# A change to a kernel

A Trainium2 kernel in Tile. Each change is traced through the code before it is run; then its result is given, and at the end why.

## The reference

~~~python
import math
import jax, jax.numpy as jnp
from jax import lax
import numpy as np
D_MODEL = 1024
BATCH = 1
SEQ = 2048
DEPTH = 1
DEC_BATCH = 8
DEC_SEQ = 1
PAST_LEN = 16384
PAGE_SIZE = 128
MIX_W = D_MODEL
GROUP_W = MIX_W // 2
RET_HEADS = 4
RET_DK = GROUP_W // RET_HEADS
RET_DV = GROUP_W // RET_HEADS
HG_HEADS = 4
HG_DK = GROUP_W // HG_HEADS
HG_DV = GROUP_W // HG_HEADS
N_IN_COLS = 8 * GROUP_W
CHUNK = 64
ROPE_BASE = 10000.0
NORM_EPS = 1e-6
kernel_name = "retention_hgrn2_parallel_heads_step"
def rmsnorm(x, g):
    xf = x.astype(jnp.float32)
    y = xf * lax.rsqrt(jnp.mean(xf * xf, axis=-1, keepdims=True) + NORM_EPS)
    return (y * g.astype(jnp.float32)).astype(x.dtype)
def head_rmsnorm(o, g):
    B, L, H, dv = o.shape
    y = o * lax.rsqrt(jnp.mean(o * o, axis=-1, keepdims=True) + NORM_EPS)
    return y.reshape(B, L, H * dv) * g.astype(jnp.float32)
def rotary(x, pos):
    half = x.shape[-1] // 2
    freqs = 1.0 / (ROPE_BASE ** (jnp.arange(half, dtype=jnp.float32) / half))
    ang = pos[:, None] * freqs[None, :]
    c = jnp.cos(ang)[None, :, None, :]
    s = jnp.sin(ang)[None, :, None, :]
    x1, x2 = x[..., :half], x[..., half:]
    return jnp.concatenate([x1 * c - x2 * s, x1 * s + x2 * c], axis=-1)
def chunked_decay_recurrence(q, k, v, logf, s0):
    B, L, H, DK = q.shape
    DV = v.shape[-1]
    C = math.gcd(L, CHUNK)
    n = L // C
    def to_chunks(a):
        return a.astype(jnp.float32).reshape(B, n, C, H, a.shape[-1]).transpose(1, 0, 3, 2, 4)
    qs, ks, vs, gs = to_chunks(q), to_chunks(k), to_chunks(v), to_chunks(logf)
    mask = jnp.tril(jnp.ones((C, C), dtype=bool))[:, :, None]
    scalar_decay = logf.shape[-1] == 1
    def step(S, inp):
        qc, kc, vc, gc = inp
        b = jnp.cumsum(gc, axis=2)
        o_inter = jnp.einsum('bhtd,bhdv->bhtv', qc * jnp.exp(b), S)
        diff = b[:, :, :, None, :] - b[:, :, None, :, :]
        decay = jnp.exp(jnp.where(mask, diff, -jnp.inf))
        if scalar_decay:
            A = jnp.einsum('bhtd,bhsd->bhts', qc, kc) * decay[..., 0]
        else:
            A = jnp.einsum('bhtd,bhsd,bhtsd->bhts', qc, kc, decay)
        o = o_inter + jnp.einsum('bhts,bhsv->bhtv', A, vc)
        bC = b[:, :, -1:, :]
        S_new = jnp.exp(bC[:, :, 0, :])[..., None] * S + jnp.einsum(
            'bhsd,bhsv->bhdv', kc * jnp.exp(bC - b), vc)
        return S_new, o
    S, o = lax.scan(step, s0.astype(jnp.float32), (qs, ks, vs, gs))
    o = o.transpose(1, 0, 3, 2, 4).reshape(B, L, H, DV)
    return o, S
def mixer_layer(x, pos, s_ret, s_hg, norm_g, w_in, ret_g, hg_g, lb, w_out):
    B, L, _ = x.shape
    h = rmsnorm(x, norm_g)
    p = (h @ w_in).astype(jnp.float32)
    rq, rk, rv, rg, hq, hf, hi, hgate = jnp.split(p, 8, axis=-1)
    rq = rotary(rq.reshape(B, L, RET_HEADS, RET_DK), pos)
    rk = rotary(rk.reshape(B, L, RET_HEADS, RET_DK), pos) * (RET_DK ** -0.5)
    rv = rv.reshape(B, L, RET_HEADS, RET_DV)
    log_gamma = jnp.log1p(-jnp.exp2(-5.0 - jnp.arange(RET_HEADS, dtype=jnp.float32)))
    log_gamma = jnp.broadcast_to(log_gamma[None, None, :, None], (B, L, RET_HEADS, 1))
    o_ret, s_ret_new = chunked_decay_recurrence(rq, rk, rv, log_gamma, s_ret)
    o_ret = head_rmsnorm(o_ret, ret_g) * jax.nn.silu(rg)
    lbf = lb.astype(jnp.float32)
    logf = jnp.logaddexp(jnp.log(lbf), jnp.log1p(-lbf) + jax.nn.log_sigmoid(hf))
    kin = (1.0 - lbf) * jax.nn.sigmoid(-hf)
    hq_act = jax.nn.silu(hq)
    o_hg, s_hg_new = chunked_decay_recurrence(
        hq_act.reshape(B, L, HG_HEADS, HG_DK), kin.reshape(B, L, HG_HEADS, HG_DK),
        hi.reshape(B, L, HG_HEADS, HG_DV), logf.reshape(B, L, HG_HEADS, HG_DK), s_hg)
    o_hg = head_rmsnorm(o_hg, hg_g) * jax.nn.silu(hgate)
    o_cat = jnp.concatenate([o_ret, o_hg], axis=-1).astype(x.dtype)
    y = x + o_cat @ w_out
    return y, s_ret_new.astype(s_ret.dtype), s_hg_new.astype(s_hg.dtype)
def setup_inputs(seed: int = 0) -> dict:
    key = jax.random.key(seed)
    ks = jax.random.split(key, 12)
    f32 = jnp.float32
    return {
        "x_prompt": jax.random.normal(ks[0], (BATCH, SEQ, D_MODEL), f32),
        "x_sample": jax.random.normal(ks[1], (DEC_BATCH, DEC_SEQ, D_MODEL), f32),
        "state_ret": 0.3 * jax.random.normal(ks[2], (DEPTH, DEC_BATCH, RET_HEADS, RET_DK, RET_DV), f32),
        "state_hgrn": 0.3 * jax.random.normal(ks[3], (DEPTH, DEC_BATCH, HG_HEADS, HG_DK, HG_DV), f32),
        "norm_g": 1.0 + 0.01 * jax.random.normal(ks[4], (DEPTH, D_MODEL), f32),
        "w_in": jax.random.normal(ks[5], (DEPTH, D_MODEL, N_IN_COLS), f32) * D_MODEL ** -0.5,
        "ret_norm_g": 1.0 + 0.01 * jax.random.normal(ks[6], (DEPTH, GROUP_W), f32),
        "hg_norm_g": 1.0 + 0.01 * jax.random.normal(ks[7], (DEPTH, GROUP_W), f32),
        "hg_lb": 0.5 * jax.random.normal(ks[8], (DEPTH + 1, GROUP_W), f32),
        "w_out": jax.random.normal(ks[9], (DEPTH, 2 * GROUP_W, D_MODEL), f32) * (2 * GROUP_W) ** -0.5 * 0.5,
        "final_norm_g": 1.0 + 0.01 * jax.random.normal(ks[10], (D_MODEL,), f32),
    }
def reference(x_prompt, x_sample, state_ret, state_hgrn, norm_g, w_in, ret_norm_g, hg_norm_g,
              hg_lb, w_out, final_norm_g):
    Bp, Lp, _ = x_prompt.shape
    Bs, Ls, _ = x_sample.shape
    pos_prompt = jnp.arange(Lp, dtype=jnp.float32)
    pos_sample = PAST_LEN + jnp.arange(Ls, dtype=jnp.float32)
    lb_all = jnp.cumsum(jax.nn.softmax(hg_lb.astype(jnp.float32), axis=0), axis=0)
    hp, hs = x_prompt, x_sample
    rp_list, hp_list, rs_list, hs_list = [], [], [], []
    for l in range(DEPTH):
        zero_ret = jnp.zeros((Bp, RET_HEADS, RET_DK, RET_DV), state_ret.dtype)
        zero_hg = jnp.zeros((Bp, HG_HEADS, HG_DK, HG_DV), state_hgrn.dtype)
        hp, r_p, g_p = mixer_layer(hp, pos_prompt, zero_ret, zero_hg, norm_g[l], w_in[l],
                                   ret_norm_g[l], hg_norm_g[l], lb_all[l], w_out[l])
        hs, r_s, g_s = mixer_layer(hs, pos_sample, state_ret[l], state_hgrn[l], norm_g[l], w_in[l],
                                   ret_norm_g[l], hg_norm_g[l], lb_all[l], w_out[l])
        rp_list.append(r_p); hp_list.append(g_p); rs_list.append(r_s); hs_list.append(g_s)
    y_prompt = rmsnorm(hp, final_norm_g)
    y_sample = rmsnorm(hs, final_norm_g)
    new_ret_prompt = jnp.stack(rp_list, axis=0)
    new_hgrn_prompt = jnp.stack(hp_list, axis=0)
    new_ret_sample = jnp.stack(rs_list, axis=0)
    new_hgrn_sample = jnp.stack(hs_list, axis=0)
    return (y_prompt, y_sample, new_ret_prompt, new_hgrn_prompt, new_ret_sample, new_hgrn_sample)
_drawn_inputs = setup_inputs
def setup_inputs(seed=0):
    import zlib
    import numpy as np
    out = dict(_drawn_inputs(seed))
    spreads = {}
    factors = {'norm_g': 11.37, 'ret_norm_g': 63.413, 'hg_norm_g': 62.221, 'final_norm_g': 33.311}
    for name, (base, spread) in spreads.items():
        noise = np.random.default_rng([zlib.crc32(name.encode()), seed]).standard_normal(out[name].shape)
        drawn = base * np.exp(spread * noise) if base else spread * noise
        out[name] = __import__('jax').numpy.asarray(drawn.astype(out[name].dtype))
    for name, factor in factors.items():
        out[name] = (out[name] * factor).astype(out[name].dtype)
    return out
~~~

## The kernel

This version passes the check below. Parts that the changes do not touch are left out, as marked.

~~~python
from contextlib import ExitStack
import numpy as np
import concourse.bass as bass
import concourse.tile as tile
from concourse import mybir
from concourse._compat import with_exitstack
from concourse.masks import make_identity
F32 = mybir.dt.float32
F32R = mybir.dt.float32r
U8 = mybir.dt.uint8
AF = mybir.ActivationFunctionType
ALU = mybir.AluOpType
PSUM = bass.MemoryType.PSUM
DRAM = bass.MemoryType.DRAM
P = 128
D = 1024
KT = D // P
T = 2048
HALF = T // 2
NB = 8
NH = 4
CH = HALF // P
GW = 512
EPS = 1e-6
KSCALE = P ** -0.5
GAMMA = [1.0 - 2.0 ** (-5 - h) for h in range(NH)]
# ... lines 27 to 34 left out
def step_kernel(ctx, tc, a, out):
    nc = tc.nc
    pe, act, dve, pool, sp = nc.tensor, nc.scalar, nc.vector, nc.gpsimd, nc.sync
    const = ctx.enter_context(tc.tile_pool(name="const", bufs=1))
    sm = ctx.enter_context(tc.tile_pool(name="sm", bufs=2))
    xp = ctx.enter_context(tc.tile_pool(name="xp", bufs=1))
    wp = ctx.enter_context(tc.tile_pool(name="wp", bufs=3))
    rawp = ctx.enter_context(tc.tile_pool(name="rawp", bufs=6))
    ps_pj = ctx.enter_context(tc.tile_pool(name="ps_pj", bufs=2, space=PSUM))
    ps_lv = ctx.enter_context(tc.tile_pool(name="ps_lv", bufs=2, space=PSUM))
    ps_o = ctx.enter_context(tc.tile_pool(name="ps_o", bufs=2, space=PSUM))
    ps_tr = ctx.enter_context(tc.tile_pool(name="ps_tr", bufs=2, space=PSUM))
    dr = ctx.enter_context(tc.tile_pool(name="dr", bufs=1, space=DRAM))
    o_dram = dr.tile([8, P, T], F32, tag="o_dram", name="o_dram")
    d_dram = dr.tile([8, NB, P], F32, tag="d_dram", name="d_dram")
    vd_dram = dr.tile([2, NB, GW], F32, tag="vd_dram", name="vd_dram")
    vg_dram = [
        [[dr.tile([CH, P, GW], F32, tag=f"{x}{n}{ty}", name=f"{x}{n}{ty}") for ty in range(2)] for n in range(2)]
        for x in ("v_dram", "qg_dram", "kg_dram")
    ]
    qt_dram = dr.tile([2 * CH, P, GW], F32, tag="qt_dram", name="qt_dram")
    dg_dram = dr.tile([8, NB, P], F32, tag="dg_dram", name="dg_dram")
    a_dram = [dr.tile([P, KT, 2 * P], F32, tag=f"a_dram{p}", name=f"a_dram{p}") for p in range(8)]
    s_dram = [dr.tile([2, P, 2, 4, P], F32, tag=f"s_dram{p}", name=f"s_dram{p}") for p in range(8)]
    w_sums_dram = [
        {op: dr.tile([P, 4, GW], F32, tag=f"ws{n}{op}", name=f"ws{n}{op}") for op in ("T1", "T2", "T3", "T4")}
# ... lines 61 to 76 left out
    sp.dma_start(g_in, a["norm_g"])
# ... lines 78 to 84 left out
    lbd = const.tile([P, NH], F32, name="lbd")
    lb = const.tile([P, NH], F32, name="lb")
    lb1 = const.tile([P, NH], F32, name="lb1")
# ... lines 88 to 92 left out
    def rsqrt_mean(dst, src, n, eps):
        pool.tensor_scalar(dst, src, 1.0 / n, eps, op0=ALU.mult, op1=ALU.add)
        pool.tensor_tensor(dst, dst, mhalf[: dst.shape[0], : dst.shape[1]], op=ALU.pow)
    def hi_lo(h, l, src):
        act.activation(h, src, AF.Copy)
        dve.tensor_tensor(l, src, h.bitcast(F32), op=ALU.subtract)
    def split(r, name):
        h = wp.tile([P, D], F32R, tag="wh", name=name + "h")
        l = wp.tile([P, D], F32R, tag="wl", name=name + "l")
        hi_lo(h, l, r)
        return h, l
    def behind(f):
        last = {}
        for i in reversed(nc.cur_bb.bb.instructions):
            if i.engine in (dve.engine, act.engine, sp.engine) and i.engine not in last:
                last[i.engine] = i
                if len(last) == 3:
                    break
        with ExitStack() as es:
            for i in last.values():
                es.enter_context(tc.issue_after(i))
# ... lines 114 to 133 stand in the diff
    def x_alloc(blk):
        pl = x0p[0] if blk % 2 else xp
        x_cur[blk] = tuple(pl.tile([P, KT, 528], F32R, tag=f"x{t}{1 - blk % 2}", name=f"x{t}{blk}") for t in "hl")
    def x_load(blk, kp):
        r = rawp.tile([P, 2, 512], F32, tag="raw", name=f"xr{blk}{kp}")
        for j in range(2):
            sp.dma_start(
                r[:, :, j * 256 : j * 256 + 256], a_dram[2 * blk + j][:, 2 * kp : 2 * kp + 2]
            )
        return r
    def x_split(blk, kp, r):
        xh, xl = x_cur[blk]
        kk = slice(2 * kp, 2 * kp + 2)
        hi_lo(xh[:, kk, :512], xl[:, kk, :512], r)
    V_ORDER = [4, 5, 6, 7, 2, 3, 0, 1]
    TOK = V_ORDER + [1, 2, 4, 5, 3, 6, 7, 0] + list(range(8))
# ... lines 150 to 155 stand in the diff
    a21 = [[abp.tile([P, 4, P], F32R, tag=f"z{t}{n}", name=f"a21{t}{n}") for t in "hl"] for n in range(2)]
    side = [xp.tile([P, KT, 528], F32R, tag=f"x{t}1", name=f"wv_{t}") for t in "hl"]
    Bop = {}
    for n, op in enumerate(("B21", "B11")):
        Bop[op] = [
            t.rearrange("p k n -> p (k n)")[:, n * 2048 : n * 2048 + 2048].rearrange("p (k n) -> p k n", k=4)
# ... lines 162 to 168 stand in the diff
            return [t[k // 2][:, k % 2] for t in b12]
        return [t[:, k] for t in Bop[op]]
    bank_n = [0]
    def bank(shape, name, at=None):
        if at is not None:
            return ((ps_pj, ps_lv)[at]).tile(shape, F32, tag=("pj", "lv")[at], name=name)
        pl, tag = ((ps_pj, "pj"), (ps_lv, "lv"), (ps_o, "o"), (ps_tr, "tr"))[(0, 1, 2, 0, 1, 2, 3)[bank_n[0] % 7]]
        bank_n[0] += 1
        return pl.tile(shape, F32, tag=tag, name=name)
    xr = {}
    def tok_load(i):
        p = TOK[i]
        xr[i] = [rawp.tile([P, 4, 2 * P], F32, tag="raw", name=f"xr{i}{j}") for j in range(2)]
        for j, r in enumerate(xr[i]):
            src = a_dram[p] if spooled(i) else a["x_t"][p]
            sp.dma_start(r, src[:, 4 * j : 4 * j + 4])
        if spooled(i):
            sraw[i] = [rawp.tile([P, 2, 4, P], F32, tag="raw", name=f"S{n}_{i}") for n in range(2)]
            for n, r in enumerate(sraw[i]):
                sp.dma_start(r, s_dram[p][n])
# ... lines 189 to 194 left out
    def stats(i):
        p = V_ORDER[i]
        ms = sm.tile([P, 4], F32, tag="ms", name=f"ms{p}")
        for j in range(2):
            c = 2 * p + j
            for h in range(2):
                r = vq.tile([P, GW], F32, tag="xn", name=f"xn{c}{h}", bufs=2)
                sp.dma_start(r, a["x_prompt"][0, c * P : (c + 1) * P, h * GW : (h + 1) * GW])
                act.activation(r, r, AF.Square, accum_out=ms[:, 2 * h + j : 2 * h + j + 1])
        pool.tensor_tensor(ms[:, 0:2], ms[:, 0:2], ms[:, 2:4], op=ALU.add)
        rsqrt_mean(rs_all[:, 2 * p : 2 * p + 2], ms[:, 0:2], D, EPS)
    spread_to = {}
    dgs = {}
    def spread_dg(i):
        t = vq.tile([P, GW], F32, tag="rk", name=f"dg{i}")
        dgs[i] = [t[:, :P], t[:, P : 2 * P]]
        for dg, c in zip(dgs[i], (2 * TOK[i], 2 * TOK[i] + 1)):
            dve.tensor_scalar(dg, ident, rs_all[:, c : c + 1], None, op0=ALU.mult)
    def spread(i):
# ... lines 214 to 216 left out
        dst = vq.tile([P, GW], F32, tag="rq", name=f"rb{i}")[:, :256]
        act.activation(dst, pt.rearrange("p a b -> p (a b)"), AF.Copy)
        spread_to[i] = dst
    sop = {}
    def tok_ops(i):
        r0, r1 = xr[i]
        for j, r in enumerate((r0, r1)):
            if not spooled(i):
                for k in range(4):
                    kk = 4 * j + k
                    dve.scalar_tensor_tensor(
                        r[:, k], r[:, k], g_in[:, kk : kk + 1], spread_to[i], op0=ALU.mult, op1=ALU.mult
# ... lines 229 to 233 left out
            if not spooled(i):
                sp.dma_start(a_dram[TOK[i]][:, kk], r)
# ... lines 236 to 238 left out
        ta, tb = (rawp.tile([P, 2, 4, P], F32, tag="raw", name=f"S{n}_{i}") for n in range(2))
        s2, s3, s1, s4 = ta[:, 0], ta[:, 1], tb[:, 0], tb[:, 1]
        dve.tensor_tensor(s1, a21, a22, op=ALU.add)
# ... lines 242 to 245 left out
        for n, t in enumerate(sraw[i]):
            sp.dma_start(s_dram[TOK[i]][n], t)
    sraw = {}
    def s_split(i, m):
        hl = split(sraw[i][m].rearrange("p s k t -> p (s k t)"), f"s{i}{m}")
        for n, op in enumerate((("S2", "S3"), ("S1", "S4"))[m]):
            sop[i, op] = [
                x[:, n * 512 : n * 512 + 512].rearrange("p (k t) -> p k t", k=4) for x in hl
# ... lines 254 to 260 left out
    def v_out(n, c, ty, src):
        half, cc = divmod(c, CH)
        sp.dma_start(vg_dram[n][half][ty][cc], src)
# ... lines 264 to 271 left out
    def turn(dst, src, cs, name):
        x = src.rearrange("p (h two d) -> p h two d", two=2, d=64)
        y = dst.rearrange("p (h two d) -> p h two d", two=2, d=64)
        t1, t2 = (vq.tile([P, GW], F32, tag="xn", name=f"t{n}{name}", bufs=2) for n in range(2))
# ... lines 276 to 281 left out
        dve.tensor_tensor(
            t1[:np_].rearrange("p (h d) -> p h d", d=64), src.rearrange("p (h d) -> p h d", d=64), c, op=ALU.mult
        )
        dve.tensor_tensor(u[:np_, :, 1], x[:, :, 0], sn, op=ALU.mult)
        dve.scalar_tensor_tensor(u[:np_, :, 0], x[:, :, 1], -1.0, sn, op0=ALU.mult, op1=ALU.mult)
        dve.tensor_tensor(dst, t1[:np_], t2[:np_], op=ALU.add)
    def rot_load(i):
        rot[i] = vq.tile([P, 2, P], F32, tag="rot", name=f"rot{i}")
        sp.dma_start(rot[i], a["rot"][TOK[i]])
    rot = {}
    def v_pair(i, after):
        n_set = i // N_V
        ca = 2 * TOK[i]
        box, banks = {}, {}
        def keep(tag, ps):
            box[tag] = vq.tile([P, GW], F32, tag="u2" if tag == "u2" else "s1", name=f"{tag}_{i}")
            act.activation(box[tag], ps, AF.Copy)
        def emit(c, ty, ps, plus):
            key = n_set == 2 and ty == 0
            if key:
                pl, tag = (abp, "zh0") if c % 2 else (vq, "rk")
                o = pl.tile([P, GW], F32, tag=tag, name=f"rk{c}")
                rk[c] = o
            else:
                o = vq.tile([P, GW], F32, tag="vo", name=f"vo{i}{c}{ty}", bufs=3)
            src = o if plus else ps
            if plus == "p5":
                act.activation(o, ps, AF.Copy)
                dve.tensor_tensor(o, o, box[plus], op=ALU.add)
            elif plus:
                dve.tensor_tensor(o, ps, box[plus], op=ALU.add)
            elif not n_set:
                act.activation(o, ps, AF.Copy)
            if n_set and ty:
                sg = box[plus] if plus else o
# ... lines 317 to 320 left out
            if n_set == 1 and ty == 0:
                q_wait.append((c, o))
# ... lines 323 to 351 left out
    def q_flip():
        c, o = q_wait.pop()
# ... lines 354 to 413 left out
    def wg_decode_out(n):
# ... lines 415 to 419 left out
        sg = vq.tile([NB, GW], F32, tag="rg", name=f"gds{n}")
        act.activation(sg, u, AF.Sigmoid)
        dve.tensor_tensor(u, u, sg, op=ALU.mult)
# ... lines 423 to 436 left out
    def wg_fetch(m, op):
        wg_raw[op] = []
        g_sums = w_sums_dram[m]
        if op not in g_sums:
            k0, c0 = 4 * (int(op[1]) - 1), GW * (int(op[2]) - 1)
# ... lines 442 to 493 left out
    def plain_out(i, c, ty, ps):
        cc = 2 * V_ORDER[i] + c
        o = vq.tile([P, GW], F32, tag="vo", name=f"vp{cc}{ty}", bufs=3)
        act.activation(o, ps, AF.Copy, scale=rs_all[:, cc : cc + 1])
# ... lines 498 to 516 left out
    sp.dma_start(pk, a["pack"])
    dve.tensor_tensor(xs, xs, g_in.unsqueeze(2).to_broadcast([P, KT, NB]), op=ALU.mult)
# ... lines 519 to 566 left out
    act.activation(lb, lbd, AF.Sigmoid)
    act.activation(lb1, lbd, AF.Sigmoid, scale=-1.0)
# ... lines 569 to 575 left out
    heads = [slice(h * P, (h + 1) * P) for h in range(NH)]
    def r_load(c, x):
        rb_of[c, x] = vq.tile([P, GW], F32, tag="r" + x, name=f"r{x}{c}")
        src = qt_dram[c] if x == "q" else vg_dram["vg".index(x)][c // CH]["vg".index(x)][c % CH]
        sp.dma_start(rb_of[c, x], src)
    def r_flip(c):
        pt = ps_tr.tile([P, 4, P], F32, tag="tr", name=f"pkt{c}")
        for h, cc in enumerate(heads):
            pe.transpose(pt[:, h], rk[c][:, cc], ident)
        act.activation(zz["kT"], pt.rearrange("p a b -> p (a b)"), AF.Copy)
        for h, cc in enumerate(heads):
            act.activation(rk[c][:, cc], rk[c][:, cc], AF.Copy, scale=gkd[:, h : h + 1])
    def r_score(c):
        pa = ps_o.tile([P, 4, P], F32, tag="o", name=f"par{c}")
        for h, cc in enumerate(heads):
            pe.matmul(pa[:, h], zz["kT"][:, cc], rb_of[c, "q"][:, cc], start=True, stop=True)
        for h, cc in enumerate(heads):
            dve.scalar_tensor_tensor(zz["rA"][:, cc], pa[:, h], gk[:, h : h + 1], causal, op0=ALU.mult, op1=ALU.mult)
    def r_update(c):
        pu = ps_o.tile([P, 4, P], F32, tag="o", name=f"pur{c}")
        for h, cc in enumerate(heads):
            pe.matmul(pu[:, h], rk[c][:, cc], rb_of[c, "v"][:, cc], start=True, stop=True)
        rb_of[c, "u"] = pu
    def r_out(c):
        po = ps_o.tile([P, 4, P], F32, tag="o", name=f"por{c}")
        for h, cc in enumerate(heads):
            pe.matmul(po[:, h], zz["rA"][:, cc], rb_of[c, "v"][:, cc], start=True, stop=c == 0)
            if c:
                pe.matmul(po[:, h], rb_of[c, "q"][:, cc], zz["rS"][:, cc], start=False, stop=True)
        pu = rb_of[c, "u"]
        for h, cc in enumerate(heads):
            if c:
                dve.scalar_tensor_tensor(zz["rS"][:, cc], zz["rS"][:, cc], GAMMA[h] ** P, pu[:, h], op0=ALU.mult, op1=ALU.add)
            else:
                dve.tensor_copy(zz["rS"][:, cc], pu[:, h])
        o = vq.tile([P, GW], F32, tag="vo", name=f"obr{c}", bufs=3)
        ms = sm.tile([P, 4], F32, tag="oms", name=f"omr{c}")
        for h, cc in enumerate(heads):
            act.activation(o[:, cc], po[:, h], AF.Square, scale=P ** -0.5, accum_out=ms[:, h : h + 1])
        pool.tensor_tensor(ms, ms, epsg, op=ALU.add)
        pool.tensor_tensor(ms, ms, mhalf[:, :4], op=ALU.pow)
        for h, cc in enumerate(heads):
            dve.scalar_tensor_tensor(
                o[:, cc], po[:, h], ms[:, h : h + 1], rb_of[c, "g"][:, cc], op0=ALU.mult, op1=ALU.mult
            )
        rb_of[c, "o"] = o
    def r_turn(c):
        o = rb_of[c, "o"]
        pt = ps_tr.tile([P, 4, P], F32, tag="tr", name=f"potr{c}")
        for h, cc in enumerate(heads):
            pe.transpose(pt[:, h], o[:, cc], ident)
        for h, cc in enumerate(heads):
            act.activation(o[:, cc], pt[:, h], AF.Copy, scale=ng[:, h : h + 1])
        pool.dma_start(
            o_dram[:NH, :, c * P : (c + 1) * P].rearrange("h d t -> d h t"), o.rearrange("p (h t) -> p h t", t=P)
        )
    def r_last():
        sf = vq.tile([P, GW], F32, tag="vo", name="sf", bufs=3)
        for h, cc in enumerate(heads):
            dve.tensor_scalar(sf[:, cc], zz["rS"][:, cc], 1.0 / GAMMA[h], None, op0=ALU.mult)
        pool.dma_start(
            out["new_ret_prompt"][0, 0].rearrange("h d v -> d h v"), sf.rearrange("p (h v) -> p h v", v=P)
        )
    def r_steps(p):
        ca, cb = 2 * p, 2 * p - 1
        cb = min(cb, 2 * N_V - 1)
        at = {}
        def put(n, *f):
# ... lines 644 to 659 stand in the diff
        return at
    n_tok = len(TOK)
    SPLIT_AT = 3
    for i in range(2, n_tok):
        after = {n: [] for n in range(7)}
        m, j = i // N_V + 1, i % N_V
        if N_V <= i < 2 * N_V:
            after[2.5] = [q_flip]
        if N_V < i <= 2 * N_V:
            after.setdefault(0.5 if i < 2 * N_V else 2, []).append(q_flip)
        if i in (N_V, 2 * N_V):
# ... lines 671 to 700 left out
        if m < 3:
# ... lines 702 to 704 left out
            if j == 7:
                after[0] += [lambda m=m: wg_decode_out(m)]
                for n, (_, op, _) in enumerate(CHAIN):
                    after[n] = [lambda m=m, op=op: wg_fetch(m, op)] + after[n]
        if i >= N_V - 1 and j in (7, 0) and i < n_tok - 1:
            for n, (_, op, _) in enumerate(CHAIN):
                if (n + SPLIT_AT) // 7 == (j + 1) % N_V:
                    after[(n + SPLIT_AT) % 7] += [lambda op=op: behind(lambda: wg_split(op))]
        if i == n_tok - 1:
            after[0] += [w_load]
            after[1] += [lambda: x_alloc(0), lambda: x_raw.update({(0, kp): x_load(0, kp) for kp in range(4)})]
            for kp in range(4):
                after[3 + kp] += [lambda kp=kp: behind(lambda: x_split(0, kp, x_raw[0, kp]))]
            after[4] += [w_load]
        v_pair(i, after)
    ectx = ExitStack()
    rctx = ExitStack()
    pools = {}
# ... lines 723 to 730 stand in the diff
        pools["S"] = [up.tile([P, P], F32, tag=f"S{u}", name=f"S{u}") for u in range(NH)]
    SEGS = {
        0: [(0, 512, 0, 0), (512, 256, 1, 0), (768, 264, 1, 256)],
        1: [(0, 512, 2, 0), (512, 512, 3, 0)],
    }
    def seg_steps(w, half, seg, name, evac):
        t0, n, blk, b0 = seg
        box = {}
        def step(part):
            if part == 0:
                box["ps"] = ps_pj.tile([P, n], F32, tag="pj", name=f"pj{name}_{t0}")
# ... lines 742 to 753 left out
    def w_load_ahead():
        while len(w_ready) < min(w_used[0] + AHEAD, len(want)):
            w_load()
    def sub_steps(half, j, name, evac, seg_list=None):
        box = []
        def w():
            if not box:
                box.append(w_next(j))
            return box[0]
        return [seg_steps(w, half, seg, name, evac) for seg in SEGS[half]]
    def values(n, half, ty, h, g):
        v = pools["vp"].tile([P, 4, P], F32, tag="v", name=f"v{n}{half}{ty}{h}{g}")
        sp.dma_start(v, vg_dram[n][half][ty][4 * g : 4 * g + 4, :, h * P : (h + 1) * P].rearrange("c t d -> t c d"))
        return v
    def hgrn_proj(half, h):
        name = f"h{half}{h}"
        u = {}
        def alloc():
            if not u:
                for x, n, b in (("f", HALF + NB, 1), ("k", HALF + NB, 2), ("q", HALF + NB, 1), ("qt", HALF, 2)):
                    u[x] = pools["ep"].tile([P, n], F32, tag=f"u{x}", name=f"{x}{name}", bufs=b)
            return u
        def evac_f(t0, n, ps):
            f, k = alloc()["f"], u["k"]
            tt = slice(t0, t0 + n)
            xr = pools["tp"].tile([P, 512], F32, tag="tmp", name=f"fx{name}{t0}")
# ... lines 780 to 789 stand in the diff
            sg = pools["tp"].tile([P, 512], F32, tag="tmp", name=f"qs{name}{t0}")
            act.activation(sg[:, :n], ps, AF.Sigmoid)
            dve.tensor_tensor(q[:, tt], ps, sg[:, :n], op=ALU.mult)
            m = min(t0 + n, HALF)
            dve.tensor_tensor(qt[:, t0:m], q[:, t0:m], f[:, t0:m], op=ALU.mult)
        steps = [
            sub_steps(half, HF * NH + h, "f" + name, evac_f),
            sub_steps(half, HQ * NH + h, "q" + name, evac_q),
        ]
        return u, steps
    def tail_steps(half, hd, acol, qcol, vcol, kT, decay, old, eps, gcol, name, ksb, ns):
        st = pools["up"].tile([P, ns, P], F32, tag=f"st{ns}", name=f"st{name}")
        ob = {}
        def kt(g):
# ... lines 804 to 807 left out
            ksb[g] = pools["tp"].tile([P, 4, P], F32, tag="ks", name=f"ks{name}{g}", bufs=2)
            act.activation(ksb[g], pt, AF.Copy)
        def uu(g):
# ... lines 811 to 813 left out
            for j in range(4):
                c = 4 * g + j
                dst = st[:, c % ns] if c < CH - 1 else pools["S"][hd - NH]
                src = old if c == 0 else st[:, (c - 1) % ns]
                if src is None:
                    dve.tensor_copy(dst, pu[:, j])
                else:
                    dve.scalar_tensor_tensor(dst, src, decay(c), pu[:, j], op0=ALU.mult, op1=ALU.add)
        def oo(g):
# ... lines 823 to 830 left out
            for j in range(4):
                jk = pools["tp"].tile([P, P], F32, tag="jk", name=f"jk{name}{g}{j}", bufs=1)
# ... lines 833 to 835 left out
            ob[g] = pools["tp"].tile([P, 4, P], F32, tag="ob", name=f"ob{name}{g}", bufs=2)
            for j in range(4):
                dve.scalar_tensor_tensor(
                    ob[g][:, j], po[:, j], rs[:, j : j + 1], gcol(4 * g + j), op0=ALU.mult, op1=ALU.mult
                )
        def tr(g):
# ... lines 842 to 844 left out
            ot = pools["tp"].tile([P, 512], F32, tag="ot", name=f"ot{name}{g}", bufs=2)
            act.activation(ot, pt.rearrange("p a b -> p (a b)"), AF.Copy, scale=ng[:, hd : hd + 1])
# ... lines 847 to 849 left out
        return dict(k0=lambda: kt(0), k1=lambda: kt(1), u0=lambda: uu(0), u1=lambda: uu(1),
                    o0=lambda: oo(0), o1=lambda: oo(1), t0=lambda: tr(0), t1=lambda: tr(1))
    def joined(*fs):
        def run():
            for f in fs:
                f()
        return run
    def keep_state(half, hd, name):
# ... lines 858 to 860 left out
        dve.tensor_copy(old, pools["S"][hd - NH])
        return old
    def hgrn_rec(half, h, u):
        name = f"h{half}{h}"
        hd = NH + h
        f, k, q, qt = u["f"], u["k"], u["q"], u["qt"]
        A = pools["A"]
        box = {}
        vcol, gcol = (lambda c, n=n: box[n, c // 4][:, c % 4] for n in "vg")
        def load():
# ... lines 871 to 882 left out
        def products():
            box["fp"] = pools["ep"].tile([P, HALF], F32, tag="fp", name=f"fp{name}")
            for li in range(len(LEVELS)):
                two = spans(li).rearrange("p (n two) -> p n two", two=2)
                dve.tensor_tensor(spans(li + 1), two[:, :, 0], two[:, :, 1], op=ALU.mult)
        def update(li):
# ... lines 889 to 892 left out
            dve.tensor_tensor(
                kv[:, :, 0, :], kv[:, :, 0, :], two[:, :, 1:2].to_broadcast([P, nb, b]), op=ALU.mult
            )
            dve.tensor_tensor(
                qv[:, :, 1, :], qv[:, :, 1, :], two[:, :, 0:1].to_broadcast([P, nb, b]), op=ALU.mult
            )
        def keep(li):
            b = LEVELS[li]
            ss = pools["ep"].tile([P, 3 * 512], F32, tag="kept", name=f"kept{name}{li}")
            act.activation(ss[:, 512:], k[:, :HALF], AF.Copy)
            act.activation(
                ss[:, :512].rearrange("p (n b) -> p n b", b=b), views(b)[0][:, :, 1, :], AF.Copy
# ... lines 905 to 907 left out
        def small(dst, li, ss=None):
            b = LEVELS[li]
            m = 32 // (2 * b)
            for c in range(CH):
                for i in range(4):
# ... lines 913 to 920 left out
                    pe.matmul(dst[32 * i : 32 * i + 32, c], kk, qq, start=True, stop=True)
        def put(src, li):
            b = LEVELS[li]
            m = 32 // (2 * b)
            mk = lmask[:, li * 16 : (li + 1) * 16].rearrange("p (n b) -> p n b", b=b)
            dve.copy_predicated(
                box["Ab"].rearrange("p c (n two b) -> p c n two b", two=2, b=b)[:, :, :, 1, :],
                mk.unsqueeze(1).to_broadcast([P, CH, m, b]),
                src.rearrange("p c (n b) -> p c n b", b=b),
            )
        def scores0():
            box["Ab"] = pools["up"].tile([P, CH, 32], F32, tag="Ab", name=f"Ab{name}")
# ... lines 933 to 941 left out
            dve.tensor_tensor(
                box["Ab"], pd, id32.unsqueeze(1).to_broadcast([P, CH, 32]), op=ALU.mult
            )
            put(p0, 0)
            keep(1)
        def scores(li):
            pl = ps_lv.tile([P, 2, CH, 16], F32, tag="lv", name=f"pl{name}{li}")
            small(pl[:, 0], li, box["kept"])
            small(pl[:, 1], li + 1)
            update(li + 1)
            put(pl[:, 0], li)
            put(pl[:, 1], li + 1)
            keep(li + 2)
        def scores3():
# ... lines 956 to 971 left out
            for i in (0, 64):
                act.activation(A[i : i + 32, :, i + 32 : i + 64], p5[i : i + 32], AF.Copy)
            act.activation(A[0:64, :, 64:128], p6, AF.Copy)
            for i in range(4):
                pp = slice(32 * i, 32 * i + 32)
                act.activation(A[pp, :, pp], box["Ab"][pp], AF.Copy)
        old = keep_state(half, hd, name)
        t = tail_steps(
            half, hd, lambda c: A[:, c], lambda c: qt[:, c * P : (c + 1) * P], vcol, k,
            lambda c: spans(7)[:, c : c + 1], old, EPS, gcol, name, {}, CH,
        )
# ... lines 983 to 990 stand in the diff
        return steps
    def collect(h, u):
        for dst, key in ((dq, "q"), (dk, "k"), (df, "f")):
            dve.tensor_copy(dst[:, NH + h], u[key][:, HALF:])
    t_dram = {
        (x, n): dr.tile([P, 2, 4, GW], F32, tag=f"t{x}{n}", name=f"t_dram{x}{n}") for x in "hl" for n in range(2)
    }
    traw = {}
    def t_load_raw(k):
        traw[k] = [rawp.tile([P, 2, GW], F32, tag="raw", name=f"wot{k}{n}") for n in range(3)]
        for n in range(2):
            sp.dma_start(
# ... lines 1003 to 1014 left out
    def t_spool(k, n):
        ra, rb, t = traw[k]
        for x, y in zip("hl", split((t, ra)[n].rearrange("p a b -> p (a b)"), f"wos{k}{n}")):
            pool.dma_start(t_dram[x, n][:, :, k], y.bitcast(F32).rearrange("p (a b) -> p a b", a=2))
    dec = {}
    def d_load(hd):
        ty, h = divmod(hd, NH)
        S = rawp.tile([P, NB, P], F32, tag="raw", name=f"dS{hd}")
        vb = rawp.tile([P, NB, P], F32, tag="raw", name=f"dv{hd}")
        sp.dma_start(S, (a["state_ret"], a["state_hgrn"])[ty][0, :, h].rearrange("b d v -> d b v"))
        sp.dma_start(vb, vd_dram[ty, :, h * P : (h + 1) * P].partition_broadcast(P))
        dec["l", hd] = (S, vb)
    def d_mul(hd, n):
        ty, h = divmod(hd, NH)
        S, vb = dec["l", hd]
        if n == 0:
            kd = dk[:, hd].unsqueeze(2).to_broadcast([P, NB, P])
            dve.tensor_tensor(vb, vb, kd, op=ALU.mult)
        elif ty == 1:
            fd = df[:, hd].unsqueeze(2).to_broadcast([P, NB, P])
            dve.tensor_tensor(S, S, fd, op=ALU.mult)
    def d_add(hd):
        ty, h = divmod(hd, NH)
        S, vb = dec["l", hd]
        if ty == 0:
            dve.scalar_tensor_tensor(S, S, GAMMA[h], vb, op0=ALU.mult, op1=ALU.add)
        else:
            dve.tensor_tensor(S, S, vb, op=ALU.add)
        if hd == 0:
            dec["q"] = pools["up"].tile([P, 8, 32], F32, tag="dqp", name="dqp")
            dve.tensor_copy(dec["q"][:, :, 8:32], zero.unsqueeze(1).to_broadcast([P, 8, 24]))
            dve.tensor_copy(dec["q"][:, :, 0:8], dq)
    def d_mm(hd):
        S, vb = dec["l", hd]
        ty, h = divmod(hd, NH)
        sp.dma_start(out[("new_ret_sample", "new_hgrn_sample")[ty]][0, :, h].rearrange("b d v -> d b v"), S)
        e = pools["tp"].tile([P, 512], F32, tag="tmp", name=f"de{hd}")
        pt = ps_o.tile([P, 256], F32, tag="o", name=f"pd{hd}")
        four(pt, dec["q"][:, hd], S.rearrange("p b d -> p (b d)"), True, True)
        act.activation(e[:, :256], pt, AF.Copy)
# ... lines 1055 to 1069 left out
    def d_rs():
        dve.scalar_tensor_tensor(dec["o"], dec["o"], dec["ms"], dec["g"], op0=ALU.mult, op1=ALU.mult)
    def d_tr():
        pt = ps_tr.tile([P, 8 * NB], F32, tag="tr", name="pdt")
        pe.transpose(pt, dec["o"], ident[: 8 * NB, : 8 * NB])
        dve.tensor_tensor(
            dq, pt.rearrange("p (u b) -> p u b", b=NB), ng.unsqueeze(2).to_broadcast([P, 8, NB]), op=ALU.mult
        )
    wd = {}
    def wd_load(k):
        wd[k] = rawp.tile([P, D], F32, tag="raw", name=f"wd{k}")
        before = next(i for i in reversed(nc.cur_bb.bb.instructions) if i.engine == sp.engine)
        with tc.issue_after(before):
            sp.dma_start(wd[k], a["w_out"][k * P : (k + 1) * P, :])
# ... lines 1084 to 1087 left out
    def wd_out():
        y, ms = dec["y"], sm.tile([P, 2], F32, tag="yms", name="ymsd")[:NB]
        for i in range(2):
            cc = slice(i * GW, i * GW + GW)
            t = pools["tp"].tile([P, GW], F32, tag="tmp", name=f"yd{i}")[:NB]
            for n in range(2):
                j = 2 * i + n
                act.activation(t[:, n * 256 : n * 256 + 256], wd["ps"][32 * j : 32 * j + NB], AF.Copy)
            dve.tensor_tensor(y[:NB, cc], y[:NB, cc], t, op=ALU.add)
            act.activation(t, y[:NB, cc], AF.Square, accum_out=ms[:, i : i + 1])
        pool.tensor_tensor(ms[:, 0:1], ms[:, 0:1], ms[:, 1:2], op=ALU.add)
        rsqrt_mean(ms[:, 0:1], ms[:, 0:1], D, EPS)
        dve.scalar_tensor_tensor(y[:NB], y[:NB], ms[:, 0:1], fg[:NB], op0=ALU.mult, op1=ALU.mult)
        pool.dma_start(out["y_sample"], y[:NB])
    side_at = []
    for hd, at in enumerate((4.22, 5.01, 5.24, 6.01, 6.16, 6.31, 7.01, 7.22)):
        steps = [d_load, lambda hd: d_mul(hd, 0), lambda hd: d_mul(hd, 1), d_add, d_mm]
        for f, d in zip(steps, (0, 0.06, 0.085, 0.11, 0.25)):
            side_at.append((at + d, lambda f=f, hd=hd: f(hd)))
    for k, at in enumerate((0.5, 1.1, 2.1, 3.1)):
        steps = [t_load_raw] + [lambda k, n=n: t_sum(k, n) for n in range(4)]
        steps += [lambda k, n=n: t_spool(k, n) for n in range(2)]
        for f, d in zip(steps, (0, 0.1, 0.115, 0.13, 0.145, 0.17, 0.22)):
            side_at.append((at + d, lambda f=f, k=k: f(k)))
# ... lines 1112 to 1114 left out
    def place(steps, extra):
        out_, extra = [], list(extra)
        for n, s in enumerate(steps):
            while extra and extra[0][0] <= n / len(steps):
                out_.append((0, extra.pop(0)[1]))
            out_.append(s)
        return out_ + [(0, s) for _, s in extra]
    def merge(fill, rec, span=0.98):
        total, due = sum(w for w, _ in fill), sum(w for w, _ in rec)
        at, n, need = 0.0, 0, 0.0
        for w, s in fill:
            while n < len(rec) and (need + rec[n][0]) * span * total <= at * due:
# ... lines 1127 to 1131 left out
        for _, s in rec[n:]:
            s()
    def weave(steps, extra, lo=0.0, hi=1.0):
        out_, n = [], 0
        for i, s in enumerate(steps):
            while n < len(extra) and lo + (hi - lo) * n / len(extra) <= i / len(steps):
                out_.append((0, extra[n]))
                n += 1
            out_.append(s)
        return out_ + [(0, e) for e in extra[n:]]
    def unit(i):
        half, h = order[i]
        u, subs = hgrn_proj(half, h)
        steps = []
        if i in SEG_MAJOR:
            for n in range(len(SEGS[half])):
# ... lines 1148 to 1152 left out
                steps += group
        else:
            for sub in subs:
                for g in sub:
                    steps += g
        return steps, u
    SEG_MAJOR = (0, 3, 4, 7)
    def x_steps(blk):
# ... lines 1161 to 1163 left out
        def load(kp):
            raw[kp] = x_load(blk, kp)
        def part(kp):
            behind(lambda: x_split(blk, kp, raw[kp]))
            if kp + 1 < 4:
                load(kp + 1)
        return [lambda: (x_alloc(blk), load(0))] + [lambda kp=kp: part(kp) for kp in range(4)]
    wo = []
    def wo_steps(i):
        def alloc():
            pl = x0p[0] if i else xp
            wo.append(tuple(pl.tile([P, 4, D], F32R, tag=f"x{t}{1 - i}", name=f"wo{t}{i}") for t in "hl"))
        def part(j):
            oh, ol = wo[i]
            k = 4 * i + j
            r = rawp.tile([P, D], F32, tag="raw", name=f"wor{k}")
            sp.dma_start(r, a["w_out"][k * P : (k + 1) * P, :])
            act.activation(oh[:, j], r, AF.Copy)
# ... lines 1182 to 1191 left out
    rec = []
    tail = r_steps(N_V)
    tail_f = [lambda n=n: [f() for f in tail[n]] for n in sorted(tail)]
    for i in range(len(order)):
        fill, u = unit(i)
        fill = place(fill, [(at, lambda f=f: behind(f)) for at, f in side_steps(i)])
        if i == 0:
            head = [n for n, (w, f) in enumerate(fill) if w][:8]
            early = [fill[n][1] for n in head]
            fill = [x for n, x in enumerate(fill) if n not in head]
# ... lines 1202 to 1208 stand in the diff
            x0p.append(ctx.enter_context(tc.tile_pool(name="x0p", bufs=1, side="right")))
            x_alloc(1)
            scan_pools()
        merge(fill, rec)
        rec = hgrn_rec(*order[i], u)
    fg = pools["tp"].tile([P, D], F32, tag="fg", name="fg", bufs=1)
    sp.dma_start(fg, a["final_norm_g"].partition_broadcast(P))
    Top = {}
    t1, t2 = [], []
    def topv(op, k):
# ... lines 1219 to 1221 left out
    def t_load(n, pair):
        for x, t in zip("hl", Top[n]):
            pool.dma_start(t, t_dram[x, pair[0]][:, pair[1]])
    def t2_load():
        for x in "hl":
            t2.append([pools["vp"].tile([P, GW], F32R, tag="v", name=f"oT2{x}{n}") for n in range(4)])
            for n in range(4):
                pool.dma_start(t2[-1][n], t_dram[x, 0][:, 0, n])
    def y_load(x_src, n, name):
        y = rawp.tile([P, D], F32, tag="raw", name=f"y{name}")
        sp.dma_start(y[:n], x_src)
        return y
    def finish_y(ps, y, dst, n, name, junk):
        ms = sm.tile([P, 2], F32, tag="yms", name=f"yms{name}")
        for i in range(2):
            cc = slice(i * 512, (i + 1) * 512)
            dve.tensor_tensor(y[:n, cc], ps[i][:n], y[:n, cc], op=ALU.add)
            act.activation(junk()[:n], y[:n, cc], AF.Square, accum_out=ms[:n, i : i + 1])
        pool.tensor_tensor(ms[:n, 0:1], ms[:n, 0:1], ms[:n, 1:2], op=ALU.add)
        rsqrt_mean(ms[:n, 0:1], ms[:n, 0:1], D, EPS)
        dve.scalar_tensor_tensor(y[:n], y[:n], ms[:n, 0:1], fg[:n], op0=ALU.mult, op1=ALU.mult)
        pool.dma_start(dst, y[:n])
    junks = [0]
    def junk():
        junks[0] += 1
        return pools["tp"].tile([P, 512], F32, tag="tmp", name=f"yj{junks[0]}")
    oc = {}
    def o_load(c):
        r = rawp.tile([P, 8, P], F32, tag="raw", name=f"or{c}")
        sp.dma_start(r, o_dram[:, :, c * P : (c + 1) * P].rearrange("h p t -> p h t"))
        oc[c] = split(r.rearrange("p h t -> p (h t)"), f"oc{c}_")
# ... lines 1253 to 1284 left out
    def op_load(i):
        oraw[i] = [rawp.tile([P, 8, P], F32, tag="raw", name=f"or{c}") for c in (2 * i, 2 * i + 1)]
        for c, r in zip((2 * i, 2 * i + 1), oraw[i]):
            sp.dma_start(r, o_dram[:, :, c * P : (c + 1) * P].rearrange("h p t -> p h t"))
# ... lines 1289 to 1291 left out
    def queued(f, engines):
        with ExitStack() as es:
            for e in engines:
                before = next(i for i in reversed(nc.cur_bb.bb.instructions) if i.engine == e.engine)
                es.enter_context(tc.issue_after(before))
            f()
    def op_s12(i):
        a11, a12, a21, a22 = op_views(i)
        ta, tb = (rawp.tile([P, 2, 4, P], F32, tag="raw", name=f"oS{n}_{i}") for n in range(2))
        osum[i] = (ta, tb)
        dve.tensor_tensor(tb[:, 0], a21, a22, op=ALU.add)
# ... lines 1303 to 1308 left out
    def op_pair(i, src, n0, n1, pl=None):
# ... lines 1310 to 1312 left out
        else:
            h, l = (pl.tile([P, D], F32R, tag="q" + t, name=f"op{i}{n0}{t}", bufs=2) for t in "hl")
# ... lines 1315 to 1323 left out
    def op_a22(i):
        h, l = (pools["tp"].tile([P, GW], F32R, tag=t, name=f"op{i}A22{t}", bufs=2) for t in ("ks", "ob"))
# ... lines 1326 to 1328 left out
    def xr_load(i):
        for c in (2 * i, 2 * i + 1):
            xro[c] = op.tile([P, D], F32, tag="xro", name=f"xro{c}", bufs=3)
            sp.dma_start(xro[c], a["x_prompt"][0, c * P : (c + 1) * P, :])
    def y_sq(c, col, ms):
        jk = pools["tp"].tile([P, GW], F32, tag="tmp", name=f"yj{c}{col}")
        act.activation(jk, xro[c][:, col], AF.Square, accum_out=ms)
    def y_out(c, ms, last):
        rows = slice(c * P, (c + 1) * P)
        pool.tensor_tensor(ms[:, 0:1], ms[:, 0:1], ms[:, 1:2], op=ALU.add)
        rsqrt_mean(ms[:, 0:1], ms[:, 0:1], D, EPS)
        cols = [slice(0, 512), slice(512, D)] if last else [slice(0, D)]
        for n, cc in enumerate(cols):
            dve.scalar_tensor_tensor(
                xro[c][:, cc], xro[c][:, cc], ms[:, 0:1], fg[:, cc], op0=ALU.mult, op1=ALU.mult
            )
            ((sp, act)[n] if last else pool).dma_start(out["y_prompt"][0, rows, cc], xro[c][:, cc])
    def o_pair(i, after):
        ca, cb = 2 * i, 2 * i + 1
        last = cb == T // P - 1
        box = {}
        lo, hi = slice(0, GW), slice(GW, D)
        ms = {c: sm.tile([P, 2], F32, tag="yms", name=f"yms{c}") for c in (ca, cb)}
        def keep(key):
            box[key] = pools["tp"].tile([P, GW], F32, tag="tmp", name=f"o{key}_{i}")
# ... lines 1354 to 1415 left out
    for x in "hl":
        t1.append([
            pools["vp"].tile([P, GW], F32R, tag="v", name=f"oT1{x}{n}") if x == "h"
# ... lines 1419 to 1439 left out
        after = {}
# ... lines 1441 to 1530 left out
~~~

## The check

Each version is built for the chip and then run in the instruction-level simulator with its race detector on. The run must end, and the outputs must be finite and agree with the reference within bounds. A version can fail by a data race, a semaphore race, a deadlock, NaN or inf, wrong values, a read of memory that it has not written, or a refusal by the build. The simulator fills memory that was never written with NaN and refuses most reads of bytes that still belong to an earlier tile. Tile gives a tile its slot at its first write; tiles of one tag take their slots in the order in which the code first writes them, while other ready work may be reordered; a deadlock over slots is found when the kernel is built.

## Change 1, to the kernel above

~~~diff
--- before.py
+++ after.py
@@ -114,20 +114,32 @@
             f()
     order = [(half, h) for half in range(2) for h in range(NH)]
     want = [g * NH + h for half, h in order for g in (HF, HQ)]
-    w_ready = []
+    w_ready, w_stores = [], []
+    w_kept = [dr.tile([2 * NH, P, D], F32, tag=f"w_kept{t}", name=f"w_kept{t}") for t in "hl"]
     w_used = [0]
     def w_load():
         if len(w_ready) < len(want):
             n, j = len(w_ready), want[len(w_ready)]
+            if n >= 2 * NH:
+                hl = tuple(wp.tile([P, D], F32R, tag="w" + t, name=f"w{n}_{t}") for t in "hl")
+                for t, x in zip(hl, w_kept):
+                    sp.dma_start(t.bitcast(F32), x[n - 2 * NH])
+                w_ready.append(hl)
+                return
             r = rawp.tile([P, D], F32, tag="raw", name=f"wr{n}")
             sp.dma_start(r, a["w_in"][j])
             w_ready.append(split(r, f"w{n}_"))
+            for t, x in zip(w_ready[-1], w_kept):
+                w_stores.append((x[n], t))
     def w_next(j):
         n = w_used[0]
         assert want[n] == j
         while len(w_ready) <= n:
             w_load()
         w_used[0] += 1
+        while w_stores:
+            dst, t = w_stores.pop(0)
+            pool.dma_start(dst, t.bitcast(F32))
         return w_ready[n]
     x_cur = {}
     x0p = []
@@ -150,6 +162,7 @@
     N_V = len(V_ORDER)
     vctx = ExitStack()
     vq = vctx.enter_context(tc.tile_pool(name="vq", bufs=1))
+    vt = vctx.enter_context(tc.tile_pool(name="vt", bufs=1))
     actx = ExitStack()
     abp = actx.enter_context(tc.tile_pool(name="abp", bufs=1, side="right"))
     ablk = [abp.tile([P, 6, 4, P], F32R, tag=f"ab{t}", name=f"ab_{t}") for t in "hl"]
@@ -162,7 +175,7 @@
             for t in side
         ]
     for op in ("T2", "T3", "T1", "B22", "T4"):
-        Bop[op] = [vq.tile([P, 4, GW], F32R, tag=op + t, name=op + t) for t in "hl"]
+        Bop[op] = [vt.tile([P, 4, GW], F32R, tag=op + t, name=op + t) for t in "hl"]
     b12 = [[wp.tile([P, 2, GW], F32R, tag="w" + t, name=f"B12{t}{n}") for n in range(2)] for t in "hl"]
     def wv(op, k):
         if op == "B12":
@@ -644,16 +657,15 @@
             at.setdefault(n, []).extend(f)
         if p:
             put(0, lambda: r_load(cb, "g"))
-            put(0.5, lambda: r_flip(cb))
-            put(1.5, lambda: r_score(cb), lambda: r_update(cb))
-            put(2.5, lambda: r_out(cb))
-            put(4.5, lambda: r_turn(cb))
+            put(1, lambda: r_flip(cb))
+            put(2, lambda: r_score(cb), lambda: r_update(cb))
+            put(3, lambda: r_out(cb))
+            put(5, lambda: r_turn(cb))
         if p:
             put(0.5, lambda: r_turn(ca - 2))
         if p < N_V:
-            late = 0 if p else 0.5
-            put(2.5, lambda: r_load(ca, "q"), lambda: r_load(ca, "v"))
-            put(3 + late, lambda: r_flip(ca))
+            put(3, lambda: r_load(ca, "q"), lambda: r_load(ca, "v"))
+            put(3.5, lambda: r_flip(ca))
             put(4, lambda: r_load(ca, "g"))
             put(4.5, lambda: r_score(ca), lambda: r_update(ca))
             put(5.5, lambda: r_out(ca), lambda: r_load(ca + 1, "q"), lambda: r_load(ca + 1, "v"))
@@ -723,8 +735,8 @@
     def scan_pools():
         vctx.close()
         pools["ep"] = ectx.enter_context(tc.tile_pool(name="ep", bufs=1, side="right"))
+        pools["vp"] = ctx.enter_context(tc.tile_pool(name="vp", bufs=12))
         pools["tp"] = ctx.enter_context(tc.tile_pool(name="tp", bufs=4))
-        pools["vp"] = ctx.enter_context(tc.tile_pool(name="vp", bufs=12))
         up = pools["up"] = rctx.enter_context(tc.tile_pool(name="up", bufs=1))
         pools["A"] = up.tile([P, CH, P], F32, tag="Ah", name="Ah")
         dve.memset(pools["A"], 0.0)
@@ -780,10 +792,8 @@
             sg = pools["tp"].tile([P, 512], F32, tag="tmp", name=f"fs{name}{t0}")
             act.activation(sg[:, :n], ps, AF.Sigmoid)
             act.activation(xr[:, :n], ps, AF.Sigmoid, scale=-1.0)
-            dve.tensor_scalar(
-                f[:, tt], sg[:, :n], lb1[:, h : h + 1], lb[:, h : h + 1], op0=ALU.mult, op1=ALU.add
-            )
-            dve.tensor_scalar(k[:, tt], xr[:, :n], lb1[:, h : h + 1], None, op0=ALU.mult)
+            act.activation(f[:, tt], sg[:, :n], AF.Identity, scale=lb1[:, h : h + 1], bias=lb[:, h : h + 1])
+            act.activation(k[:, tt], xr[:, :n], AF.Copy, scale=lb1[:, h : h + 1])
         def evac_q(t0, n, ps):
             f, q, qt = (alloc()[x] for x in ("f", "q", "qt"))
             tt = slice(t0, t0 + n)
@@ -983,8 +993,8 @@
         def last():
             if half == 1:
                 pool.dma_start(out["new_hgrn_prompt"][0, 0, h], pools["S"][hd - NH])
-        steps = [(0, scores0), (2.3, lambda: scores(1)), (0, load), (2.3, lambda: scores(3)), (2.3, scores3)]
-        steps += [(1.9, t["k0"]), (0.9, joined(t["u0"], t["k1"])), (1.1, t["u1"]),
+        steps = [(1.0, scores0), (2.3, lambda: scores(1)), (0, load), (2.3, lambda: scores(3)), (2.3, scores3)]
+        steps += [(1.9, t["k0"]), (0.3, t["k1"]), (0.9, t["u0"]), (0.8, t["u1"]),
                   (1.2, t["o0"]), (0.6, t["o1"]), (1.4, t["t0"]), (0.6, t["t1"]), (0, last)]
         if half == 0:
             steps.insert(0, (0, lambda: collect(h, u)))
@@ -1202,7 +1212,7 @@
             x_raw.update({(1, kp): x_load(1, kp) for kp in range(4)})
             for n, f in enumerate(early):
                 f()
-                if n in (0, 2, 4, 6, 7):
+                if n in (0, 1, 2, 4, 6, 7):
                     tail_f.pop(0)()
             r_last()
             actx.close()
~~~

### Trace

1. The hunks, in diff order.
 - `w_load`/`w_next`: new DRAM tiles `w_kept` "h" and "l", `[8, P, D]` F32. Loads `n >= 8` fill `wh`/`wl` directly by SP DMA. Stores are deferred through `w_stores` and issued on Pool.
 - New pool `vt` in `vctx`. The T2, T3, T1, B22 and T4 operands move there from `vq`.
 - `r_steps`: points move 0.5→1, 1.5→2, 2.5→3, 4.5→5, and `r_flip(ca)` is always at 3.5.
 - `scan_pools`: `vp` opens before `tp`.
 - `evac_f`: two DVE `tensor_scalar` become ACT Identity and ACT Copy.
 - `hgrn_rec`: `scores0` gets weight 1.0, and `k1` runs before `u0`.
 - Early fill: tail pops go from five to six.

2. Does load n name the right weight? `want` is half-major with two entries per head, so 16 entries, and `want[n] == want[n-8]`. Load 8 reads `x[0]`, load 11 reads `x[3]`, load 15 reads `x[7]`. `w_kept` has 8 rows, so indices 0..7 are all in bounds.

3. Are rows written, in program order, before they are read? `w_load` 0 appends two stores, and `w_next` 0 issues them after its own load loop. Entry 1, loaded early by the second `after[4] += [w_load]`, is flushed by that same `w_next`. A middle entry, n=4, is loaded at most AHEAD uses early and flushed at the next `w_next`. Row 7 would be missed only if load 15 came with no `w_next` since load 7. The value of AHEAD is left out, but `wp` has three slots, which passing lookahead fits, while these loads are eight apart. A DRAM pool tile is tracked by Tile, so SP's load waits for Pool's store. The Trainium skill says a completion semaphore is needed there because DMA queues do not order each other; Tile emits it.

4. Can the store see a recycled `wh` slot? Store n is another reader of tile n, and its release includes every accessor. The store is emitted at the next `w_next`, before tile n+3 is needed. For its data, Pool's store waits only for the split of tile n, which no Pool instruction feeds. No cycle appears.

5. Is the DMA legal? The store reads `t.bitcast(F32)` into F32 and the load writes `t.bitcast(F32)` from F32. The Trainium skill's DMA page says a float32r destination always casts and casting is SWDGE-only; the bitcast makes the SP transfer a plain copy. The bits were already rounded by the first split, so values match. Open point: the other printed reloads of F32R tiles, `pool.dma_start(t, t_dram...)`, keep the F32R dtype. Whether the builder demands an F32R producer for an F32R matmul operand is not stated. That remains a risk and is no finding.

6. `vt`: same tags, shapes and one buffer each, so the bytes only move. Stack close is LIFO: `vt` then `vq`, with `actx` on the other side closed before it. Swapping `vp` and `tp` keeps both totals, and `up` still opens last on the left. Tile orders reuse of the memory.

7. `r_steps` for 0 < p < 8, new order: 0 load g(cb); 0.5 turn(ca-2); 1 flip(cb); 2 score, update(cb); 3 out(cb), load q,v(ca); 3.5 flip(ca); 4 load g(ca); 4.5 score, update(ca); 5 turn(cb); 5.5 out(ca), load q,v(ca+1).
 - `kT` is written by flip(ca) after score(cb) read it.
 - `rq` is replaced after out(cb).
 - `rg` is replaced at 4, after out(cb) at 3.
 - `rb_of[cb,"o"]` is set at 3 and read at 5.
 - `pu` spans one unit in the ps_o tag, as long as before; the other slot carries `po`.
 - For p=0, `r_load(0,"q")` now sits at 3, flip stays at 3.5 and score at 4.5, so nothing is read early.
 - Key emission of `rk[ca+1]` in `zh0` might precede update(cb) at 2. The points of emission are left out; if it does, its first write waits for a reader that does not depend on it.

8. Tail, p=8: `cb = min(15, 15)`. Keys are 0, 0.5, 1, 2, 3, 5, so six entries. The pops at n in (0,1,2,4,6,7) are six: load g(15), turn(14), flip(15), score/update(15), out(15), turn(15). `r_last` reads `rS` after out(15), and `actx.close()` follows the last `zh0` reader. The counts agree.

9. `evac_f`: ACT computes scale·x+bias with `[P,1]` operands, giving `sg*lb1+lb`, the same formula. Copy with a per-partition scale already occurs in `plain_out`. The skill's activation page puts identity and copy in every table set. `sg` and `xr` are F32 in SBUF, as are `f` and `k`.

10. `hgrn_rec` weights: the old sum is 14.6, the new 15.6. `scores0` now fires at about 0.98/15.6 = 6.3% of the fill. The new unit's first `f` evacuation ends its 512-column segment at about 25%, so the single `uf` slot's old reads still come first.

11. `uq` also has one slot. `scores3`'s threshold moves from 6.9·0.98/14.6 = 46% to 7.9·0.98/15.6 = 49.6%. In SEG_MAJOR units 3, 4 and 7, the first `q` evacuation ends near 50%, so it may now be coded before `scores3`. Does that lock? The new `q` write waits for old readers; those need the old `q`, `k` and level banks, while the blocked evacuation holds a `pj` bank and `tmp`. Work placed by `behind` could wait on that DVE write; `d_mm` takes ps_o, but the one of unit 4, placed at 0.47, and the one of unit 7 at 0.26 are ahead of the evacuation; the one of unit 7 at 0.47 comes after it. No cycle follows from the printed lines. The lines of `scores3` that take banks are left out.

12. `k1` before `u0`: the `ks` tag has two buffers, g=0 and g=1 fill both, and `u0` reads `ksb[0]`. Both `tr` banks are freed by their ACT copies.

13. Weighing: no certain fault was met. The riskiest new access is the SP load of `w_kept` into F32R tiles, closed for order by the flush in `w_next` eight uses earlier and for values by the rounded bits; its remaining exposure is a builder check on the producer's dtype. Second comes the tighter `uq` timing. The forecast is a pass.

Verdict before the run: it passes the check (chance of passing: 68 in 100).

### Result

The version passed the check.

## Why change 1 passed

A near version produced NaN or inf:

~~~text
NonfiniteError: o_dram_86 has 65536 nan elements, 50%
~~~

From that version to this one:

~~~diff
--- before.py
+++ after.py
@@ -1213,5 +1213,5 @@
             for n, f in enumerate(early):
                 f()
-                if n in (0, 2, 4, 6, 7):
+                if n in (0, 1, 2, 4, 6, 7):
                     tail_f.pop(0)()
             r_last()
~~~

The easiest place to break is the tail that drains the last retention chunk. For p = 8, `cb = min(cb, 2 * N_V - 1)` gives 15. The old points 0, 0.5, 1.5, 2.5, 4.5 were five keys, with `r_flip(15)` and `r_turn(14)` sharing 0.5. Moving the flip to 1 splits that key: now 0, 0.5, 1, 2, 3, 5, and `tail_f` makes one entry per key. The list (0, 1, 2, 4, 6, 7) pops exactly six, so `put(5, lambda: r_turn(cb))` is emitted.

The near version popped five. It still ran `r_out(15)`, so `r_last` had its state, but `r_turn(15)` was never emitted. That function alone writes `o_dram[:NH, :, 1920:2048]`: 4 * 128 * 128 = 65536 elements. A chunk read covers 8 * 128 * 128 = 131072, so the unwritten part is the 50% in the message. The message does not name the chunk; the counts fit this one. The deciding rule, that each sorted key needs one pop, comes from the code; NaN in unwritten memory comes from the check's description.

The other large addition also holds: `want[n] == want[n-8]`, rows 0 to 7 are in bounds, and each `w_next` flushes pending stores. Chip behaviour was not run.

The trace in hindsight. Step 8 decided it: six keys against six pops, recounted correctly. Step 13 named the `w_kept` load as the riskiest access, while the near failure lay in step 8's count. Its "in `w_next` eight uses earlier" is not established: the load indices are eight apart, but load n+8 may run ahead of use n+8 by an AHEAD that is not printed. The order still holds through the flush.

The sums 14.6 and 15.6 and the thresholds 6.3%, 46% and 49.6% recount correctly. Steps 10, 11 and 12 rested partly on left-out lines (`spans`, segment weights, banks of `scores3` and `kt`), and step 7 left the `zh0` key timing open. The pass settles for the simulator the doubts on the F32R reload, `uq` and `zh0`.

To carry over. When steps move between keys of a schedule whose last trip is drained by a fixed list of pops, recount the distinct keys of that trip against the pops, and name the write that an unpopped entry would leave out.
